# A change to a kernel

A Trainium2 kernel in raw Bass. Each change is traced through the code before it is run; then its result is given, and at the end why.

## The inputs

From the reference program:

~~~python
D_MODEL = 1024
BATCH = 1
SEQ = 1024
DEPTH = 1
D_MIX = D_MODEL
D_LRU = D_MIX // 2
LRU_BLOCKS = 8
LRU_BLOCK = D_LRU // LRU_BLOCKS
LRU_C = 8.0
CONV_W = 4
CONV_LEFT = 2
N_ATT_HEADS = 4
D_ATT = D_MIX - D_LRU
HEAD_DV = D_ATT // N_ATT_HEADS
HEAD_DK = HEAD_DV // 2
QK_W = N_ATT_HEADS * 2 * HEAD_DK
D_IN_PROJ = 2 * D_LRU + 2 * QK_W + D_ATT
SPLITS = [D_LRU, 2 * D_LRU, 2 * D_LRU + QK_W, 2 * D_LRU + 2 * QK_W]
N_BUCKETS = 32
MAX_DISTANCE = 128
Q_BLOCK = 128
N_EXPERTS = 16
EC_FACTOR = 2
D_FF_EXPERT = D_MODEL
EPS = 1e-6
D_PLE = 256
D_MIX_2 = 2 * D_MODEL
D_SSM = D_MIX_2 // 2
D_CONF = D_MIX_2 - D_SSM
SSM_HEAD_DIM = 64
SSM_HEADS = D_SSM // SSM_HEAD_DIM
SSM_GROUPS = 2
SSM_HPG = SSM_HEADS // SSM_GROUPS
SSM_STATE = 128
SSM_CONV_K = 4
CHUNK = 128
CONF_K = 31
LN_EPS = 1e-5
RMS_EPS = 1e-5
COLS = (D_SSM,
        D_SSM,
        SSM_GROUPS * SSM_STATE,
        SSM_GROUPS * SSM_STATE,
        SSM_HEADS,
        2 * D_CONF,
        D_CONF)
def setup_inputs(seed=0):
    out = dict(first_inputs(seed))
    for name, value in second_inputs(seed + 1).items():
        if name != "x":
            out[name + "_2"] = value
    return out
def setup_inputs(seed=0):
    import zlib
    import numpy as np
    out = dict(_drawn_inputs(seed))
    spreads = {}
    factors = {'lru_b_a': 2.707,
     'g_q': 8.0,
     'g_k': 8.0,
     'lambda_qk': 4.237,
     'g_attn_out': 6.791,
     'rel_bias': 4.001,
     'g_norm2': 3.363}
    for name, (base, spread) in spreads.items():
        noise = np.random.default_rng([zlib.crc32(name.encode()), seed]).standard_normal(out[name].shape)
        drawn = base * np.exp(spread * noise) if base else spread * noise
        out[name] = jnp.asarray(drawn.astype(out[name].dtype))
    for name, factor in factors.items():
        out[name] = (out[name] * factor).astype(out[name].dtype)
    return out
~~~

## The kernel

This version passes the check below. Parts that the changes do not touch are left out, as marked.

~~~python
import math
import numpy as np
import concourse.bass as bass
from concourse import mybir
from contextlib import ExitStack
F32 = mybir.dt.float32
F32R = mybir.dt.float32r
U32 = mybir.dt.uint32
ALU = mybir.AluOpType
ACT = mybir.ActivationFunctionType
AX = mybir.AxisListType
P = 128
D = 1024
S = 1024
KD = D // P
NT = S // P
HALF = 512
EPS = 1e-6
NLRU = 4
HEADS = 4
DK = 64
NB = 32
NEAR = 3 * P
BIAS_W = (NT - 1) * P + S
LAM_INIT = 0.8 - 0.6 * math.exp(0.0)
# ... lines 26 to 40 left out
def program(nc, A, one_hot, out):
    def dram(name, shape):
        return nc.dram_tensor(name, shape, F32, kind="Internal").ap()
    bias_rows = dram("bias_rows", (HEADS, P * HALF))
# ... lines 45 to 57 left out
    U_GATE1 = len(units)
# ... lines 59 to 84 left out
    with ctx:
# ... lines 86 to 88 left out
        def sem(name, kept=False):
            s = nc.alloc_semaphore(name=name)
            if not kept:
                first_block_sems.append(s)
            return s
# ... lines 94 to 99 left out
        def rounded(name, first, shape):
            return nc.alloc_sbuf_tensor_at(name, shape, F32R, offset=ARENA + first * 4096)
        ident = sb("ident", [P, P])
        ones = sb("ones", [P, P])
# ... lines 104 to 109 left out
        Q = ctx.enter_context(nc.psum_tensor("Q", [P, 8, HALF], F32))
        def tiles(first, count=1, width=1024):
            a = arena[:, first * 1024:first * 1024 + count * width]
            return a.rearrange("p (k n) -> p k n", k=count) if count > 1 else a
        def bank2(pair):
            return Q[:, 2 * pair:2 * pair + 2, :].rearrange("p a b -> p (a b)")
# ... lines 116 to 132 left out
        qk_gain = small_cols(2)
        lam_in = small_cols(4)
        lam_pr = small_cols(4)
        lam = small_cols(2)
# ... lines 137 to 141 left out
        eps_col = small_cols(1)
# ... lines 143 to 159 left out
        def v_link(ins):
            counts["v"] += 1
            ins.then_inc(v_done, 1)
            nc.vector.wait_ge(v_done, counts["v"])
# ... lines 164 to 167 left out
        def g_link(ins):
            counts["g"] += 1
            ins.then_inc(g_done, 1)
            nc.gpsimd.wait_ge(g_done, counts["g"])
        def log1p(link, out, e, s, s2):
            link(nc.vector.tensor_scalar_add(s, e, 2.0))
            link(nc.vector.reciprocal(s, s))
            link(nc.vector.tensor_tensor(s, s, e, ALU.mult))
            link(nc.vector.tensor_tensor(s2, s, s, ALU.mult))
            link(nc.vector.tensor_scalar(out, s2, 2.0 / 15, 2.0 / 13, ALU.mult, ALU.add))
# ... lines 178 to 207 left out
        def unit(pe, u):
            pe.wait_ge(w_ready[u % NU], unit_level(u))
            return ring[u % NU]
        def moe_slot(s):
            return W[:, s, :].rearrange("p (k n) -> p k n", k=4) if s < NU else tiles(26 + 4 * (s - NU), 4)
        x_sb = tiles(0, 8)
# ... lines 214 to 220 stand in the diff
        row_cols = tiles(14)[:, 0:3 * KD]
        mod_cols = tiles(14)[:, 3 * KD:5 * KD]
        c_in = sem("c_in")
        row_in = sem("row_in")
        mod_in = sem("mod_in")
        small_in = sem("small_in")
# ... lines 227 to 231 left out
        for i in range(6):
            used_at[U_GATE1 + i] = (mod_mm, 5 + i)
# ... lines 234 to 245 left out
        def bc_row(v, n):
            return v.rearrange("(o n) -> o n", o=1).broadcast_to((P, n))
        def mod_product(pe, w, bank):
            for k in range(KD // GROUPS):
                for g in range(GROUPS):
                    kg = KD // GROUPS * g + k
                    ins = nc.tensor.matmul(Q[P // 4 * g:P // 4 * g + P // 4, bank, :], c_bc[:, kg], w[:, kg],
                                           start=k == 0, stop=k == KD // GROUPS - 1)
            ins.then_inc(mod_mm, 1)
        def small_loads(queue):
# ... lines 256 to 258 left out
            for j in range(4):
                col(conv_w[:, NLRU * j:NLRU * j + NLRU], A["conv_w"][0, j, 0].rearrange("(m p) -> p m", p=P))
            col(conv_b, A["conv_b"][0].rearrange("(m p) -> p m", p=P))
# ... lines 262 to 273 left out
        with nc.Block() as block:
# ... lines 275 to 283 left out
            def _(act):
                act.dma_start(c_col, A["c"][0].rearrange("(k p) -> p k", p=P), allow_slow_non_contiguous=True).then_inc(c_in, 16)
                act.dma_start(row_stack[0:2 * KD], A["b_mod"][0, 0:2 * D].rearrange("(m p) -> m p", p=P)).then_inc(row_in, 16)
                act.dma_start(row_stack[2 * KD:], A["g_norm1"][0].rearrange("(m p) -> m p", p=P)).then_inc(row_in, 16)
# ... lines 288 to 304 left out
            def _(pool):
# ... lines 306 to 310 left out
                nc.gpsimd.memset(eps_col, EPS).then_inc(consts, 1)
# ... lines 312 to 317 left out
            def _(dve):
# ... lines 319 to 329 left out
                for t in range(NT):
# ... lines 331 to 333 left out
                    if t % 2:
                        dve.wait_ge(tr_mm, t)
                        nc.vector.tensor_copy(hT[:, :, P * (t - 1):P * t],
                                              bank2(0).rearrange("p (k n) -> p k n", k=KD)).then_inc(tr_even, 1)
# ... lines 338 to 376 left out
        qk = tiles(24, 8)
# ... lines 378 to 416 left out
        with nc.Block() as block:
            @block.sync
            def _(sync):
                sync.wait_ge(h_scaled, KD)
                for d in range(2):
                    for g, name in enumerate(("lru_w_a", "lru_w_x")):
                        for half in range(2):
                            src = A[name][0, d].rearrange("(b two) c n -> two c b n", two=2)[half]
                            sync.dma_start(gate_w[DK * half:DK * half + DK, 2 * d + g], src).then_inc(gate_in, 16)
# ... lines 426 to 487 left out
            def _(dve):
                def scaled(k):
                    nc.vector.tensor_scalar(h_whole[:, k], hT[:, k], mod_cols[:, KD + k:KD + k + 1],
                                            mod_cols[:, k:k + 1], ALU.mult, ALU.add).then_inc(h_scaled, 1)
# ... lines 492 to 495 left out
                def in_rest(f):
                    dve.wait_ge(in_high_ready, f + 1)
                    src, high, low = feature_parts(f) if f < FEATURES else v_parts(f - FEATURES)
                    nc.vector.tensor_tensor(low, src, high.bitcast(F32), ALU.subtract).then_inc(in_low_ready, 1)
                def copy_x(m):
                    dve.wait_ge(proj_mm, m + 1)
                    nc.vector.tensor_copy(x_lru[:, m, LEFT:LEFT + S], bank2(m)).then_inc(proj_v, 1)
# ... lines 503 to 515 left out
                def recurrence(j):
# ... lines 517 to 519 left out
                    nc.vector.scalar_tensor_tensor(t_r, t_r, 1.0, t_t, ALU.add, ALU.mult).then_inc(ratio_ready, 1)
# ... lines 521 to 576 left out
            def _(act):
                def h_first(k):
                    act.wait_ge(h_scaled, k + 1)
                    nc.scalar.activation(h1_high[:, k], h_whole[:, k], ACT.Copy).then_inc(h1_high_ready, 1)
                def in_first(f):
# ... lines 582 to 590 left out
                    nc.scalar.activation(high, src, ACT.Copy).then_inc(in_high_ready, 1)
                def evacuate(f):
                    n = feature_at(f)
                    act.wait_ge(proj_mm, n + 1)
                    if f < 8:
                        nc.scalar.activation(z_gelu[f - 4], bank2(n % 4), ACT.Gelu_apprx_tanh).then_inc(proj_s, 1)
                    else:
                        nc.scalar.activation(qk[:, f - 8], bank2(n % 4), ACT.Copy).then_inc(proj_s, 1)
                def gates(j):
# ... lines 600 to 602 left out
                    for g, dst in enumerate((t_r, t_i)):
# ... lines 604 to 606 left out
                        nc.scalar.activation(dst, bank2(n % 4), ACT.Sigmoid, bias=lru_b[:, b0:b0 + 1])\
# ... lines 608 to 610 left out
                    nc.scalar.activation(t_a, t_r, ACT.Exp, scale=c8[:, c0:c0 + 1])
                    nc.scalar.activation(t_t, t_r, ACT.Tanh, scale=c8n[:, c0:c0 + 1])
                    nc.scalar.activation(t_r, t_r, ACT.Exp, scale=c16[:, c0:c0 + 1]).then_inc(gates_ready, 1)
# ... lines 614 to 623 left out
                nc.scalar.activation(e_, e_, ACT.Exp, scale=-1.0).then_inc(lam_exp, 1)
                for f in (5, 6):
                    in_first(f)
                for j in range(STEPS):
# ... lines 628 to 631 left out
                    nc.scalar.activation(t_r, t_r, ACT.Sqrt).then_inc(root_ready, 1)
# ... lines 633 to 639 left out
        hot = tiles(6)[0:NB, 0:HALF]
        table_bc = tiles(7)[0:NB, 0:HEADS * P].rearrange("b (h p) -> b h p", h=HEADS)
        bias_near = [tiles(14 + h // 2)[:, HALF * (h % 2):HALF * (h % 2) + HALF] for h in range(HEADS)]
        bias_all = arena[:, 16 * 1024:16 * 1024 + HEADS * BIAS_W].rearrange("p (h n) -> p h n", h=HEADS)
        hot_in, table_ready = sem("hot_in"), sem("table_ready")
        near_mm, near_ready = sem("near_mm"), sem("near_ready")
# ... lines 646 to 654 stand in the diff
        def y_rest(dve, m):
# ... lines 656 to 662 stand in the diff
        part_ready = sem("part_ready")
        row_mm = sem("row_mm")
        mod_added = sem("mod_added")
        scale_made = sem("scale_made")
        def mod_half(u):
            return mod_rows[u - u % 2][:, HALF * (u % 2):HALF * (u % 2) + HALF]
        with nc.Block() as block:
# ... lines 670 to 687 stand in the diff
                    ins = nc.gpsimd.affine_select(out=a, in_=a, compare_op=ALU.is_equal, fill=0.0, base=base,
                                                  pattern=pattern, channel_multiplier=per_row)
                    ins.then_inc(masks, 1)
# ... lines 691 to 710 stand in the diff
                        pe.wait_ge(mod_added, i)
# ... lines 712 to 742 stand in the diff
                    act.wait_ge(mod_mm, 5 + i)
# ... lines 744 to 766 stand in the diff
                    m = mod_half(4 + i)
                    dve.wait_ge(row_mm, i + 1)
                    nc.vector.tensor_tensor(m, Q[:, 4, :], m, ALU.add).then_inc(mod_added, 1)
                for h in range(HEADS):
                    ins = nc.vector.tensor_copy(table_bc[:, h], table_h[0:NB, h:h + 1].broadcast_to((NB, P)))
                ins.then_inc(table_ready, 1)
                nc.vector.tensor_tensor(lam_pr[0:DK, 0:2], lam_in[0:DK].rearrange("p (a b) -> p a b", b=2)[:, :, 0],
                                        lam_in[0:DK].rearrange("p (a b) -> p a b", b=2)[:, :, 1],
# ... lines 775 to 807 stand in the diff
        score_mm = sem("score_mm")
        max_ready = sem("max_ready")
        exp_ready = sem("exp_ready")
        w_row = sem("w_row")
        wT_mm, wT_ready = sem("wT_mm"), sem("wT_ready")
        pv_mm, o_ready = sem("pv_mm"), sem("o_ready")
        v_att = sem("v_att")
        o_rows = tiles(24, HEADS).rearrange("p h (t n) -> p h t n", t=NT)
        o_square = tiles(23)[:, HALF:HALF + P]
        o_ssq, o_inv = (arena[:, 38 * 1024 + HEADS * NT * j:38 * 1024 + HEADS * NT * (j + 1)] for j in range(2))
        SPARE = (U_OUT + 2) % NU
        W1_EARLY = rounded("out_high1", 10, [P, KD // 2, HALF])
# ... lines 820 to 824 left out
        def out_first(act, n, k):
            act.wait_ge(w_ready[(U_OUT + n) % NU], unit_level(U_OUT + n))
            src, high, _ = out_parts(n, k)
            nc.scalar.activation(high, src, ACT.Copy).then_inc(out_high_ready, 1)
        def out_rest(dve, n, k):
            dve.wait_ge(out_high_ready, KD * n + k + 1)
            src, high, low = out_parts(n, k)
            nc.vector.tensor_tensor(low, src, high.bitcast(F32), ALU.subtract).then_inc(out_low_ready, 1)
        SPLIT_AT = 20
        with nc.Block() as block:
            @block.tensor
            def _(pe):
                def scores(i):
                    h, t = divmod(i, NT)
                    for j in range(2):
                        if i:
                            pe.wait_ge(max_ready, 2 * (i - 1) + j + 1)
                        rows = slice(DK * j, DK * j + DK)
                        for half in range(2):
                            ins = nc.tensor.matmul(Q[:, 2 * j + half, :], qk[rows, h, P * t:P * t + P],
                                                   qk[rows, 4 + h, HALF * half:HALF * half + HALF],
# ... lines 846 to 873 left out
            def _(dve):
                def maxima(i):
                    h, t = divmod(i, NT)
                    bias = bias_all[:, h, P * (NT - 1 - t):P * (NT - 1 - t) + S]
# ... lines 878 to 941 left out
        att_high, att_low = rounded("att_high", 28, [P, HEADS, S]), rounded("att_low", 24, [P, HEADS, S])
# ... lines 943 to 964 left out
                                                                         "aff_tr", "affT_ready"))
        top_ready, top_tr, top_kept = sem("top_ready"), sem("top_tr"), sem("top_kept")
        late_part = tiles(0)[:, 0:HALF]
        late_row = tiles(1)
        late_row_ready = sem("late_row_ready")
        uses(U_OUT, out_mm, NT, 2)
# ... lines 971 to 976 stand in the diff
                for t in range(NT):
                    sync.wait_ge(x2_ready, t + 1)
                    sync.dma_start(tokens_acc[P * t:P * t + P], x2[:, t]).then_inc(x2_stored, 16)
                    sync.wait_ge(h2_ready, t + 1)
                    sync.dma_start(ffn_in[P * t:P * t + P], h2[t % 4]).then_inc(h2_stored, 16)
# ... lines 982 to 988 left out
            def _(pe):
                def three(n, t, k):
                    bank, at = Q[:, (NT * n + t) % 4, :], slice(P * t, P * t + P)
# ... lines 992 to 1013 left out
                def turn(t):
# ... lines 1015 to 1017 left out
                    else:
                        pe.wait_ge(att_low_ready, HEADS)
# ... lines 1020 to 1068 left out
            def _(act):
                nc.scalar.activation(o_inv, o_ssq, ACT.Sqrt, bias=eps_col, scale=1.0 / P).then_inc(osq_ready, 1)
                for m in range(2, NLRU):
                    nc.scalar.activation(y_high[m][:], y_lru[:, m], ACT.Copy).then_inc(ylru_high_ready, 1)
# ... lines 1073 to 1091 left out
                nc.scalar.activation(aff_pair, aff_pair, ACT.Exp).then_inc(exped, 1)
                for i in range(2):
# ... lines 1094 to 1096 left out
                    nc.scalar.activation(late_part, Q[:, 0, :], ACT.Copy).then_inc(part_ready, 1)
# ... lines 1098 to 1101 left out
            def _(pool):
                for i in range(2):
                    m = mod_half(10 + i)
                    pool.wait_ge(late_row_ready, i + 1)
                    nc.gpsimd.tensor_tensor(m, m, late_row[:, HALF * i:HALF * i + HALF], ALU.add)
            @block.vector
            def _(dve):
                def add_mix(n, t):
                    i = NT * n + t
                    dve.wait_ge(out_mm, i + 1)
                    half = slice(HALF * n, HALF * n + HALF)
# ... lines 1113 to 1117 left out
                    ins = nc.vector.tensor_tensor(x2[:, t, half], x2[:, t, half], gated[i % 2], ALU.add)
# ... lines 1119 to 1123 left out
                def head_rest(h):
                    dve.wait_ge(att_high_ready, h + 1)
                    nc.vector.scalar_tensor_tensor(att_low[:, h], bank2(2 + h % 2), go_col,
                                                   att_high[:, h].bitcast(F32), ALU.mult, ALU.subtract)\
                        .then_inc(att_low_ready, 1)
                dve.wait_ge(osq_ready, 1)
                v_link(nc.vector.reciprocal(o_inv, o_inv))
# ... lines 1131 to 1136 left out
                head_rest(1)
                scale_head(3)
                head_rest(2)
                head_rest(3)
                for k in range(KD // 2):
                    out_rest(dve, 1, k)
# ... lines 1143 to 1150 stand in the diff
                    v_link(nc.vector.reciprocal(rstd[:, t:t + 1], rstd[:, t:t + 1]))
                    if t >= 4:
                        dve.wait_ge(h2_stored, 16 * (t - 3))
                        dve.wait_ge(h2_tr, t - 3)
                    v_link(nc.vector.scalar_tensor_tensor(h2[t % 4], x2[:, t], rstd[:, t:t + 1], SCALE2,
                                                          ALU.mult, ALU.mult))
                    nc.vector.tensor_tensor(h2[t % 4], h2[t % 4], SHIFT2, ALU.add).then_inc(h2_ready, 1)
# ... lines 1158 to 1162 left out
                nc.vector.tensor_tensor(aff, raw, top.broadcast_to((P, 2, HT, E)), ALU.subtract).then_inc(shifted, 1)
                dve.wait_ge(exped, 1)
                v_link(nc.vector.tensor_reduce(total, aff, AX.X, ALU.add))
                v_link(nc.vector.reciprocal(total, total))
# ... lines 1167 to 1180 left out
                v_link(nc.vector.tensor_tensor(best_f, top_f[0:E], late_f, ALU.subtract))
                v_link(nc.vector.tensor_tensor(best_f, best_f, early, ALU.mult))
                nc.vector.tensor_tensor(best_f, best_f, late_f, ALU.add).then_inc(top_ready, 1)
# ... lines 1184 to 1187 left out
        x_high, x_low = rounded("x_high", 4, [P, KD, P]), rounded("x_low", 5, [P, KD, P])
        h_high, h_low = rounded("h_high", 6, [P, KD, P]), rounded("h_low", 7, [P, KD, P])
        NB_C = 4
        w_high = [rounded(f"w_high{j}", f, [P, 2, D]) for j, f in enumerate((8, 10, 14, 16))]
        w_low = [rounded(f"w_low{j}", f, [P, 2, D]) for j, f in enumerate((18, 20, 22, 24))]
# ... lines 1193 to 1220 left out
        with nc.Block() as block:
# ... lines 1222 to 1296 left out
            def _(act):
                def rounded_turn(dst):
                    return nc.scalar.activation(dst[:], bank2(3).rearrange("p (k n) -> p k n", k=KD), ACT.Copy)
                def high(r, j):
# ... lines 1301 to 1304 left out
                    nc.scalar.activation(split_of(r, j)[0][:], chunk_src(r, j), ACT.Copy).then_inc(high_ready, 1)
                def silu(r, first=False):
# ... lines 1307 to 1309 left out
                    nc.scalar.activation(silu_a, bank2(0), ACT.Silu).then_inc(sa_ready, 1)
# ... lines 1311 to 1342 left out
            def _(dve):
                def low(r, j):
                    wh, wl = split_of(r, j)
                    dve.wait_ge(high_ready, nth(r, j) + 1)
                    nc.vector.tensor_tensor(wl[:], chunk_src(r, j), wh[:].bitcast(F32), ALU.subtract).then_inc(low_v, 1)
# ... lines 1348 to 1405 left out
            def _(pool):
# ... lines 1407 to 1412 left out
                def scatter(e):
# ... lines 1414 to 1416 left out
                    nc.gpsimd.indirect_dma_start(
                        out=tokens_acc, out_offset=bass.IndirectOffsetOnAxis(ap=idx[:, e:e + 1], axis=0),
                        in_=y_e, in_offset=None, compute_op=ALU.add).then_inc(y_added, 16)
# ... lines 1420 to 1446 left out
        with nc.Block() as block:
# ... lines 1448 to 1461 left out
            def _(act):
                act.dma_start(emb_g, bc_row(A["ln_emb_g_2"], D)).then_inc(vec_in, 16)
                act.dma_start(emb_b, bc_row(A["ln_emb_b_2"], D)).then_inc(vec_in, 16)
# ... lines 1465 to 1482 left out
                for t in range(NT):
                    act.wait_ge(emb_var, t + 1)
                    nc.scalar.activation(rstd[:, t:t + 1], mv[:, 1:2], ACT.Sqrt, bias=eps5_col).then_inc(emb_root, 1)
# ... lines 1486 to 1506 left out
            def _(dve):
                def low_part(t):
                    dve.wait_ge(emb_T, t + 1)
                    cols_t = slice(P * t, P * t + P)
                    nc.vector.tensor_tensor(hT_low[:, :, cols_t], bank2(t % 2).rearrange("p (k n) -> p k n", k=KD),
                                            hT_high[:, :, cols_t].bitcast(F32), ALU.subtract).then_inc(emb_T_low, 1)
                dve.wait_ge(vec_in, 32)
                for t in range(NT):
# ... lines 1515 to 1523 left out
                    nc.vector.scalar_tensor_tensor(xt[:, t], xt[:, t], rstd[:, t:t + 1], emb_b,
                                                   ALU.mult, ALU.add).then_inc(emb_ready, 1)
# ... lines 1526 to 1607 left out
        with nc.Block() as block:
# ... lines 1609 to 1671 left out
            def _(act):
# ... lines 1673 to 1676 left out
                def high_part(i):
# ... lines 1678 to 1683 left out
                    nc.scalar.activation(high, src, ACT.Copy).then_inc(split_high, 1)
                def squares():
                    act.wait_ge(in2_mm, place["mean", 0] + 1)
                    for k in range(KD):
# ... lines 1688 to 1690 left out
                        nc.scalar.activation(conf_sq[k % 2], conf[:, k], ACT.Square).then_inc(sq_ready2, 1)
                def conf_silu(k):
                    act.wait_ge(conf_scaled, k + 1)
                    nc.scalar.activation(conf[:, k], conf[:, k], ACT.Silu, bias=vecs[:, k, 38:39],
                                         scale=vecs[:, k, 37:38]).then_inc(conf_act, 1)
                nc.scalar.activation(dt_cols[:, 1:2], dt_cols[:, 1:2], ACT.Exp).then_inc(rate_ready, 1)
                for todo, what in act_list:
                    if todo == "high":
                        high_part(what)
                        if what == DT_AT + 3:
                            act.wait_ge(dt_folded, 16 * NT)
                            s_link(nc.scalar.activation(dt_e, dt_f, ACT.Abs))
                            nc.scalar.activation(dt_e, dt_e, ACT.Exp, scale=-1.0).then_inc(dt_exp, 1)
                        if what == DT_AT + 4:
                            act.wait_ge(seg_shift, 1)
                            nc.scalar.activation(dt_q, dt_q, ACT.Exp, scale=-1.0).then_inc(seg_e, 1)
# ... lines 1707 to 1755 left out
            def _(dve):
# ... lines 1757 to 1768 left out
                def gated_value(what):
# ... lines 1770 to 1772 left out
                    nc.vector.scalar_tensor_tensor(u_sb[:, m % U_HELD], bank2(n % 4), vecs[:, m, 40:41],
                                                   sig, ALU.add, ALU.mult).then_inc(in2_v, 1)
# ... lines 1775 to 1796 left out
                def low_part(i):
                    src, high, low = split_of2(i)
                    dve.wait_ge(split_high, i + 1)
                    nc.vector.tensor_tensor(low, src, high.bitcast(F32), ALU.subtract).then_inc(split_low, 1)
# ... lines 1801 to 1844 left out
                for k in range(KD):
                    nc.vector.scalar_tensor_tensor(conf[:, k], bank2(n % 4), -1.0 / D, conf[:, k],
                                                   ALU.mult, ALU.add).then_inc(centred, 1)
# ... lines 1848 to 1885 left out
        with nc.Block() as block:
# ... lines 1887 to 1958 left out
            def _(act):
                for i in range(STEPS):
                    c, g = divmod(i, 2)
                    if g == 0:
# ... lines 1963 to 1965 left out
                        nc.scalar.activation(turned[c % 2], Q[:, 2, 0:256], ACT.Copy).then_inc(turned_ready, 1)
# ... lines 1967 to 1975 left out
                    nc.scalar.activation(grown[i % 3], bank2(2), ACT.Exp).then_inc(grown_ready, 1)
                    act.wait_ge(relu_ready, i + 1)
                    nc.scalar.activation(decayed[i % 3], decayed[i % 3], ACT.Exp, scale=-1.0).then_inc(decay_ready, 1)
# ... lines 1979 to 1983 left out
            def _(dve):
# ... lines 1985 to 2033 left out
                def update(i):
                    c, g = divmod(i, 2)
                    if c < NT - 1:
# ... lines 2037 to 2041 left out
                        nc.vector.tensor_tensor(sg, sg, Q[:, 7, :], ALU.add).then_inc(state_ready, 1)
# ... lines 2043 to 2097 left out
        def root_2(act, t):
            act.wait_ge(var2, t + 1)
            nc.scalar.activation(rstd[:, t:t + 1], mv[:, 1:2], ACT.Sqrt, bias=eps5_col).then_inc(root2_, 1)
        with nc.Block() as block:
            @block.sync
            def _(sync):
# ... lines 2104 to 2106 left out
                for dst, v in ((b_out, A["b_out_2"][0]), (ln1_g, A["ln1_g_2"][0])):
                    sync.dma_start(dst, bc_row(v, D)).then_inc(rows_in, 16)
                send_units(sync, U_OUT2 + 2)
                rows_of = h_emb.rearrange("(t p) d -> p t d", p=P)
                sync.wait_ge(ysum_ready, 2)
                for t in (0, 4):
                    sync.dma_start(res[:, t:t + 3], rows_of[:, t:t + 3]).then_inc(res_in[0], 16)
                sync.wait_ge(ysum_mm, 1)
                for t in (3, 7):
                    sync.dma_start(res[:, t], rows_of[:, t]).then_inc(res_in[1], 16)
                sync.wait_ge(res_scaled, NT)
                sync.dma_start(ln1_b, bc_row(A["ln1_b_2"][0], D)).then_inc(ln1_b_in, 16)
                send_units(sync, U_OUT2 + 4)
                sync.dma_start(p_sb, A["p_2"][0, 0].rearrange("(t p) q -> p t q", p=P)).then_inc(p_in, 16)
                sync.dma_start(w_ple, A["w_ple_proj_2"][0].rearrange("(k p) n -> p k n", p=P)).then_inc(tail_in, 16)
                for dst, v in ((ln2_g, A["ln2_g_2"][0]), (ln2_b, A["ln2_b_2"][0])):
                    sync.dma_start(dst, bc_row(v, D)).then_inc(tail_in, 16)
# ... lines 2124 to 2129 left out
            def _(pool):
                for s in range(1, 6):
                    slot = home_of(U_OUT2 + s)
                    for k in range(KD):
                        src, low, high = ring[slot][:, k], ring_low[:, slot, k], unit_high[s % 2][:, k].bitcast(F32)
                        pool.wait_ge(unit_high_ready, KD * s + k + 1)
                        nc.gpsimd.tensor_tensor(low, src, high, ALU.subtract).then_inc(unit_low_ready, 1)
# ... lines 2137 to 2220 left out
            def _(act):
                def unit_high_part(s):
# ... lines 2223 to 2227 left out
                    if s in (2, 3):
                        for k in range(KD):
                            ins = nc.scalar.activation(ring[slot][:, k], ring[slot][:, k], ACT.Copy,
                                                       scale=vecs[:, k, 39:40])
# ... lines 2232 to 2245 left out
                for b in range(KD):
                    act.wait_ge(gated_y, b + 1)
                    nc.scalar.activation(z_sb[:, b], y_ssm[:, b], ACT.Square).then_inc(ysq_ready, 1)
# ... lines 2249 to 2256 left out
                for t in range(NT):
                    act.wait_ge(var1, t + 1)
                    nc.scalar.activation(rstd[:, t:t + 1], mv[:, 1:2], ACT.Sqrt, bias=eps5_col).then_inc(root1, 1)
# ... lines 2260 to 2265 left out
                for i in range(2 * NT):
                    if i == 2:
                        act.wait_ge(p_tr, 1)
                        for j in range(2):
                            nc.scalar.activation(pT[:, j], bank2(j), ACT.Copy).then_inc(pT_ready, 1)
# ... lines 2271 to 2280 left out
            def _(dve):
                def normed(t, g, b, var, root, ready):
                    norm_stats(t, res[:, t])
                    nc.vector.tensor_copy(mx[:, 0:1], mv[:, 0:1]).then_inc(var, 1)
                    dve.wait_ge(root, t + 1)
# ... lines 2286 to 2291 left out
                def first_low(k):
                    dve.wait_ge(unit_high_ready, k + 1)
                    slot = home_of(U_OUT2)
                    nc.vector.tensor_tensor(ring_low[:, slot, k], ring[slot][:, k], unit_high[0][:, k].bitcast(F32),
                                            ALU.subtract).then_inc(first_low_ready, 1)
# ... lines 2297 to 2310 left out
                def y_low_part(t):
                    dve.wait_ge(y_high_ready, t + 1)
                    nc.vector.tensor_tensor(y_low[:, :, tile_cols(t)], y_ssm[:, :, tile_cols(t)],
                                            y_high[:, :, tile_cols(t)].bitcast(F32), ALU.subtract).then_inc(y_low_ready, 1)
# ... lines 2315 to 2338 left out
                for s in range(2):
# ... lines 2340 to 2351 left out
                    if s == 0:
                        dve.wait_ge(yroot_ready, 1)
                        nc.vector.reciprocal(y_rs, y_rs).then_inc(y_scaled, 1)
                y_low_part(NT - 1)
                dve.wait_ge(y_scaled, 1)
                for i, (s, t) in enumerate(y_order):
                    half = slice(HALF * (s - 2), HALF * (s - 2) + HALF)
                    for g in range(2):
# ... lines 2360 to 2362 left out
                        nc.vector.scalar_tensor_tensor(res[:, t, half], Q[:, 4 + j % 4, :],
                                                       y_rs[:, NT * g + t:NT * g + t + 1], res[:, t, half],
                                                       ALU.mult, ALU.add).then_inc(res_part, 1)
# ... lines 2366 to 2412 left out
~~~

## The check

Each version is built for the chip and then run in the instruction-level simulator with its race detector on. The run must end, and the outputs must be finite and agree with the reference within bounds. A version can fail by a data race, a semaphore race, a deadlock, NaN or inf, wrong values, a read of memory that it has not written, or a refusal by the build. The simulator fills memory that was never written with NaN and refuses most reads of bytes that still belong to an earlier tile. The race detector takes semaphore waits and drains, with what follows from them, as order. Queue order serves between TensorE's matmuls and transposes, except in the row-tile case below; on another engine it does not order a compute instruction's write after an earlier compute instruction's read, whatever the distance. It also counts as data races, when nothing orders them, two engines on one PSUM bank and 32-partition quadrant, reads included; two matmuls from different row tiles of one tiling mode into one bank and quadrant; and two Pool instructions in which different Q7 cores both read or both write the same 16 partitions, the cores being counted from each operand's start partition. A wait on an engine's compute instruction covers its earlier compute instructions. Most reads of SBUF or PSUM bytes last written under another tensor's name are refused, padding included.

## Change 1, to the kernel above

~~~diff
--- before.py
+++ after.py
@@ -214,7 +214,7 @@
         hT = tiles(16, 8)
         GATE1, SHIFT2, SCALE2, GATE2 = (tiles(t) for t in (12, 32, 33, 13))
         mod_rows = {4: GATE1, 6: SHIFT2, 8: SCALE2, 10: GATE2}
-        gain2 = tiles(3)
+        gain2 = tiles(2)
         GROUPS = 4
         mod_part = [tiles(8), tiles(9)]
         row_stack = tiles(11)[0:3 * KD, 0:P]
@@ -646,9 +646,17 @@
         bias_sent, bias_in = sem("bias_sent"), sem("bias_in")
         lam_ready, lam_mm, lam_e = sem("lam_ready"), sem("lam_mm"), sem("lam_e")
         sq_ready, sum_mm, root_q, qk_normed = sem("sq_ready"), sem("sum_mm"), sem("root_q"), sem("qk_normed")
-        VECS = 2 * 8
-        qk_sum = tiles(5)[:, 0:8 * VECS].rearrange("p (b r) -> p b r", b=8)
-        qk_spread = tiles(4)[0:VECS].rearrange("r (b p) -> r b p", b=8)
+        VECS = 2 * HEADS
+        qk_sum = tiles(5)[:, 0:HEADS * VECS].rearrange("p (b r) -> p b r", b=HEADS)
+        spread_whole = tiles(4)[:, 0:HALF]
+        qk_spread = rounded("qk_spread", 4, [P, 2, HEADS, P])[:, 1]
+        qk_parts = rounded("qk_parts", 3, [P, S])
+        sum_bank = (6, 2)
+        def rows_of(g):
+            return slice(DK * g, DK * g + VECS)
+        def rest_of(g):
+            return slice(DK * g + 32, DK * g + 32 + VECS)
+        parts_high, parts_low, mask_ready = sem("parts_high"), sem("parts_low"), sem("mask_ready")
         y_high = [rounded(f"ylru_high{m}", t, [P, S]) for m, t in enumerate((6, 7, 8, 9))]
         y_low = rounded("ylru_low", 34, [P, NLRU, S])
         ylru_high_ready, ylru_low_ready = sem("ylru_high_ready"), sem("ylru_low_ready")
@@ -656,7 +664,7 @@
             dve.wait_ge(ylru_high_ready, m + 1)
             nc.vector.tensor_tensor(y_low[:, m], y_lru[:, m], y_high[m][:].bitcast(F32), ALU.subtract)\
                 .then_inc(ylru_low_ready, 1)
-        qk_rows = tiles(2)[0:VECS]
+        qk_rows = tiles(2)
         masks, rows_inv, spread_mm = sem("masks"), sem("rows_inv"), sem("spread_mm")
         part_sb = tiles(5)[:, HALF:]
         gain2_in = sem("gain2_in")
@@ -670,18 +678,9 @@
             @block.sync
             def _(sync):
                 sync.dma_start(hot, one_hot).then_inc(hot_in, 16)
-                sync.dma_start(gain2, bc_row(A["g_norm2"][0], D)).then_inc(gain2_in, 16)
                 for u in mod_rows:
                     sync.dma_start(mod_rows[u], bc_row(A["b_mod"][0, HALF * u:HALF * u + D], D)).then_inc(mod_in, 16)
-                for h in range(HEADS):
-                    sync.wait_ge(near_ready, h + 1)
-                    sync.dma_start(bias_rows[h].rearrange("(p n) -> p n", p=P), bias_near[h]).then_inc(bias_sent, 16)
-                sync.wait_ge(bias_sent, 16 * HEADS)
-                for h in range(HEADS):
-                    skewed = bias_rows[h, P:].rearrange("(p n) -> p n", n=HALF - 1)[:, 0:NEAR]
-                    sync.dma_start(bias_all[:, h, 6 * P:6 * P + NEAR], skewed).then_inc(bias_in, 16)
                 send_units(sync, U_GATE2)
-                sync.wait_ge(bias_in, 16 * HEADS)
             @block.gpsimd
             def _(pool):
                 def choose(a, base, pattern, per_row):
@@ -691,20 +690,24 @@
                     made.append(1)
                     pool.wait_ge(masks, len(made))
                 made = []
-                for a in (qk_sum, qk_spread):
-                    g_link(nc.gpsimd.memset(a, 1.0))
-                choose(qk_sum[0:DK], 0, [[-2, 8], [1, VECS]], 0)
-                choose(qk_sum[DK:P], -1, [[-2, 8], [1, VECS]], 0)
-                choose(qk_spread.rearrange("r b (two p) -> r b two p", two=2), 0, [[-2, 8], [-1, 2], [0, DK]], 1)
+                g_link(nc.gpsimd.memset(qk_sum, 1.0))
+                g_link(nc.gpsimd.memset(spread_whole, 1.0))
+                choose(qk_sum[0:DK], 0, [[-2, HEADS], [1, VECS]], 0)
+                choose(qk_sum[DK:P], -1, [[-2, HEADS], [1, VECS]], 0)
+                for g in range(4):
+                    choose(spread_whole[32 * g:32 * g + 32].rearrange("r (b two p) -> r b two p", b=HEADS, two=2), 0,
+                           [[-2, HEADS], [-1, 2], [0, DK]], 1)
+                nc.gpsimd.memset(qk_parts[:].bitcast(F32), 0.0).then_inc(masks, 1)
+                for h in range(HEADS):
+                    pool.wait_ge(near_ready, h + 1)
+                    pool.dma_start(bias_rows[h].rearrange("(p n) -> p n", p=P), bias_near[h]).then_inc(bias_sent, 16)
+                pool.wait_ge(bias_sent, 16 * HEADS)
+                for h in range(HEADS):
+                    skewed = bias_rows[h, P:].rearrange("(p n) -> p n", n=HALF - 1)[:, 0:NEAR]
+                    pool.dma_start(bias_all[:, h, 6 * P:6 * P + NEAR], skewed).then_inc(bias_in, 16)
+                pool.wait_ge(bias_in, 16 * HEADS)
             @block.tensor
             def _(pe):
-                pe.wait_ge(hot_in, 16)
-                pe.wait_ge(table_ready, 1)
-                for h in range(HEADS):
-                    nc.tensor.matmul(Q[:, h, :], table_bc[:, h], hot, start=True, stop=True).then_inc(near_mm, 1)
-                pe.wait_ge(lam_ready, 1)
-                nc.tensor.matmul(Q[:, 4, 0:2], ones[0:DK, :], lam_pr[0:DK, 0:2], start=True, stop=True)\
-                    .then_inc(lam_mm, 1)
                 def row_product(i):
                     pe.wait_ge(part_ready, i + 1)
                     if i:
@@ -712,31 +715,51 @@
                     else:
                         pe.wait_ge(lam_e, 1)
                     nc.tensor.matmul(Q[:, 4, :], group_row, part_sb, start=True, stop=True).then_inc(row_mm, 1)
-                pe.wait_ge(masks, 3)
+                def next_vector(i):
+                    row_product(i)
+                    if i < 5:
+                        mod_product(pe, unit(pe, U_GATE1 + i + 1), 5)
+                def sums(g):
+                    for b in range(HEADS):
+                        n = HEADS * g + b
+                        pe.wait_ge(sq_ready, n + 1)
+                        for half in range(2):
+                            ins = nc.tensor.matmul(Q[rows_of(g), sum_bank[g] + half, :], qk_sum[:, b],
+                                                   tiles(n % 2)[:, HALF * half:HALF * half + HALF],
+                                                   start=b == 0, stop=b == HEADS - 1)
+                        ins.then_inc(sum_mm, 1)
+                        if b % 2:
+                            next_vector(2 * g + b // 2)
+                def spread(g):
+                    pe.wait_ge(parts_low, g + 1)
+                    span = slice(DK * g, DK * g + 32 + VECS)
+                    for b in range(HEADS):
+                        n = HEADS * g + b
+                        if n >= 2:
+                            pe.wait_ge(qk_normed, n - 1)
+                        for half in range(2):
+                            ins = nc.tensor.matmul(Q[:, 6 * (n % 2) + half, :], qk_spread[span, b],
+                                                   qk_parts[span, HALF * half:HALF * half + HALF],
+                                                   start=True, stop=True)
+                        ins.then_inc(spread_mm, 1)
                 mod_product(pe, unit(pe, U_GATE1), 5)
-                for b in range(8):
-                    pe.wait_ge(sq_ready, b + 1)
-                    for half in range(2):
-                        ins = nc.tensor.matmul(Q[0:VECS, 6 + half, :], qk_sum[:, b],
-                                               tiles(b % 2)[:, HALF * half:HALF * half + HALF],
-                                               start=b == 0, stop=b == 7)
-                    ins.then_inc(sum_mm, 1)
-                    if b % 2:
-                        row_product(b // 2)
-                        mod_product(pe, unit(pe, U_GATE1 + b // 2 + 1), 5)
-                row_product(4)
-                mod_product(pe, unit(pe, U_GATE1 + 5), 5)
+                pe.wait_ge(lam_ready, 1)
+                nc.tensor.matmul(Q[:, 4, 0:2], ones[0:DK, :], lam_pr[0:DK, 0:2], start=True, stop=True)\
+                    .then_inc(lam_mm, 1)
+                pe.wait_ge(masks, 2)
+                sums(0)
+                pe.wait_ge(hot_in, 16)
+                pe.wait_ge(table_ready, 1)
+                for h in range(HEADS):
+                    nc.tensor.matmul(Q[:, h, :], table_bc[:, h], hot, start=True, stop=True).then_inc(near_mm, 1)
+                pe.wait_ge(near_ready, HEADS)
+                sums(1)
+                pe.wait_ge(masks, 7)
+                pe.wait_ge(mask_ready, 1)
+                spread(0)
+                next_vector(4)
                 row_product(5)
-                pe.wait_ge(mod_added, 6)
-                pe.wait_ge(near_ready, HEADS)
-                pe.wait_ge(rows_inv, 1)
-                for b in range(8):
-                    if b >= 4:
-                        pe.wait_ge(qk_normed, b - 3)
-                    for half in range(2):
-                        ins = nc.tensor.matmul(Q[:, 2 * (b % 4) + half, :], qk_spread[:, b],
-                                               qk_rows[:, HALF * half:HALF * half + HALF], start=True, stop=True)
-                    ins.then_inc(spread_mm, 1)
+                spread(1)
             @block.scalar
             def _(act):
                 def part(i):
@@ -744,23 +767,44 @@
                     if i:
                         act.wait_ge(row_mm, i)
                     nc.scalar.activation(part_sb, Q[:, 5, :], ACT.Copy).then_inc(part_ready, 1)
-                for b in range(8):
-                    if b >= 2:
-                        act.wait_ge(sum_mm, b - 1)
-                    nc.scalar.activation(tiles(b % 2), qk[:, b], ACT.Square).then_inc(sq_ready, 1)
-                    if b == 0:
-                        act.wait_ge(lam_mm, 1)
-                        nc.scalar.activation(lam_pr[:, 2:4], Q[:, 4, 0:2], ACT.Exp).then_inc(lam_e, 1)
-                    if b % 2:
-                        part(b // 2)
+                def square(n):
+                    if n >= 2:
+                        act.wait_ge(sum_mm, n - 1)
+                    nc.scalar.activation(tiles(n % 2), qk[:, n], ACT.Square).then_inc(sq_ready, 1)
+                def root(g):
+                    act.wait_ge(sum_mm, HEADS * (g + 1))
+                    nc.scalar.activation(qk_rows[rows_of(g)],
+                                         Q[rows_of(g), sum_bank[g]:sum_bank[g] + 2, :].rearrange("p a b -> p (a b)"),
+                                         ACT.Sqrt, bias=eps_col[rows_of(g)], scale=1.0 / DK).then_inc(root_q, 1)
+                def high_rows(g):
+                    act.wait_ge(rows_inv, g + 1)
+                    nc.scalar.activation(qk_parts[rows_of(g)], qk_rows[rows_of(g)], ACT.Copy).then_inc(parts_high, 1)
+                square(0)
+                square(1)
+                act.wait_ge(lam_mm, 1)
+                nc.scalar.activation(lam_pr[:, 2:4], Q[:, 4, 0:2], ACT.Exp).then_inc(lam_e, 1)
+                part(0)
+                square(2)
+                square(3)
+                act.wait_ge(masks, 6)
+                nc.scalar.activation(qk_spread, spread_whole.rearrange("r (b p) -> r b p", b=HEADS), ACT.Copy)\
+                    .then_inc(mask_ready, 1)
+                part(1)
+                root(0)
+                for n in range(HEADS, 2 * HEADS):
+                    square(n)
+                    if n == HEADS + 1:
+                        act.wait_ge(masks, 7)
+                        part(2)
+                part(3)
+                high_rows(0)
+                root(1)
                 act.wait_ge(near_mm, HEADS)
                 for m in range(2):
                     nc.scalar.activation(y_high[m][:], y_lru[:, m], ACT.Copy).then_inc(ylru_high_ready, 1)
-                act.wait_ge(sum_mm, 8)
-                nc.scalar.activation(qk_rows, bank2(3)[0:VECS], ACT.Sqrt, bias=eps_col[0:VECS], scale=1.0 / DK)\
-                    .then_inc(root_q, 1)
                 for i in (4, 5):
                     part(i)
+                high_rows(1)
             @block.vector
             def _(dve):
                 def added(i):
@@ -775,33 +819,46 @@
                                         ALU.mult).then_inc(lam_ready, 1)
                 nc.vector.tensor_scalar_mul(qk_gain[:, 0:1], qk_gain[:, 0:1], DK ** -0.5)
                 v_link(nc.vector.tensor_scalar_mul(go_col, go_col, 1.0 - LAM_INIT))
+                def invert(g):
+                    dve.wait_ge(root_q, g + 1)
+                    nc.vector.reciprocal(qk_rows[rows_of(g)], qk_rows[rows_of(g)]).then_inc(rows_inv, 1)
+                def low_rows(g):
+                    dve.wait_ge(parts_high, g + 1)
+                    nc.vector.tensor_tensor(qk_parts[rest_of(g)], qk_rows[rows_of(g)],
+                                            qk_parts[rows_of(g)].bitcast(F32), ALU.subtract).then_inc(parts_low, 1)
+                def norm(n):
+                    dve.wait_ge(spread_mm, n + 1)
+                    nc.vector.scalar_tensor_tensor(qk[:, n], qk[:, n], qk_gain[:, n // HEADS:n // HEADS + 1],
+                                                   bank2(3 * (n % 2)), ALU.mult, ALU.mult).then_inc(qk_normed, 1)
+                dve.wait_ge(lam_e, 1)
+                v_link(nc.vector.tensor_tensor(lam[:, 0:1], lam_pr[:, 2:3], lam_pr[:, 3:4], ALU.subtract))
+                v_link(nc.vector.tensor_scalar_add(lam[:, 0:1], lam[:, 0:1], LAM_INIT))
+                dve.wait_ge(mod_in, 4 * 16)
+                added(0)
+                added(1)
                 for h in range(HEADS):
                     dve.wait_ge(near_mm, h + 1)
                     nc.vector.tensor_copy(bias_near[h], Q[:, h, :]).then_inc(near_ready, 1)
+                invert(0)
+                added(2)
+                added(3)
+                low_rows(0)
                 dve.wait_ge(near_ready, HEADS)
                 for h in range(HEADS):
                     nc.vector.tensor_copy(bias_all[:, h, 0:6 * P], bias_near[h][:, 0:1].broadcast_to((P, 6 * P)))
                     nc.vector.tensor_copy(bias_all[:, h, 6 * P + NEAR:],
                                           bias_near[h][:, HALF - 1:HALF].broadcast_to((P, 6 * P)))
-                dve.wait_ge(lam_e, 1)
-                v_link(nc.vector.tensor_tensor(lam[:, 0:1], lam_pr[:, 2:3], lam_pr[:, 3:4], ALU.subtract))
-                v_link(nc.vector.tensor_scalar_add(lam[:, 0:1], lam[:, 0:1], LAM_INIT))
-                dve.wait_ge(mod_in, 4 * 16)
-                for i in range(4):
-                    added(i)
+                    if h == 1:
+                        invert(1)
+                added(4)
+                for n in range(HEADS):
+                    norm(n)
                 for m in range(2):
                     y_rest(dve, m)
-                dve.wait_ge(root_q, 1)
-                nc.vector.reciprocal(qk_rows, qk_rows).then_inc(rows_inv, 1)
-                for i in (4, 5):
-                    added(i)
-                dve.wait_ge(gain2_in, 16)
-                dve.wait_ge(mod_added, 6)
-                nc.vector.scalar_tensor_tensor(SCALE2, SCALE2, 1.0, gain2, ALU.add, ALU.mult).then_inc(scale_made, 1)
-                for b in range(8):
-                    dve.wait_ge(spread_mm, b + 1)
-                    nc.vector.scalar_tensor_tensor(qk[:, b], qk[:, b], qk_gain[:, b // 4:b // 4 + 1], bank2(b % 4),
-                                                   ALU.mult, ALU.mult).then_inc(qk_normed, 1)
+                low_rows(1)
+                added(5)
+                for n in range(HEADS, 2 * HEADS):
+                    norm(n)
         TURNS = HEADS * NT
         score = [[tiles(14), tiles(15)], [tiles(4), tiles(5)], [tiles(2), tiles(3)]]
         wT = [tiles(0).rearrange("p (k n) -> p k n", k=NT), tiles(1).rearrange("p (k n) -> p k n", k=NT)]
@@ -971,6 +1028,7 @@
         with nc.Block() as block:
             @block.sync
             def _(sync):
+                sync.dma_start(gain2, bc_row(A["g_norm2"][0], D)).then_inc(gain2_in, 16)
                 sync.dma_start(tiles(16, 8), A["x"][0].rearrange("(t p) d -> p t d", p=P)).then_inc(x_again, 16)
                 sync.dma_start(router_w[:], A["w_router"][0].rearrange("(k p) e -> p k e", p=P),
                                allow_slow_non_contiguous=True).then_inc(router_in, 16)
@@ -1143,8 +1201,11 @@
                 dve.wait_ge(x_again, 16)
                 for t in range(NT):
                     add_mix(0, t)
+                dve.wait_ge(gain2_in, 16)
+                nc.vector.scalar_tensor_tensor(SCALE2, SCALE2, 1.0, gain2, ALU.add, ALU.mult).then_inc(scale_made, 1)
                 for k in range(KD // 2, KD):
                     out_rest(dve, 1, k)
+                dve.wait_ge(scale_made, 1)
                 for t in range(NT):
                     add_mix(1, t)
                     dve.wait_ge(root2, t + 1)
~~~

### Trace

1. Hunks in order.
 - gain2: tile 3 to tile 2.
 - Block setup: VECS 16 to 8; qk_sum [P,4,8] in tile 5; spread_whole in the first half of tile 4; F32R qk_spread in its second half; F32R qk_parts in tile 3; sum banks (6,2); new semaphores parts_high, parts_low, mask_ready.
 - qk_rows: all partitions of tile 2.
 - sync: gain2 load and bias DMAs removed.
 - Pool: six masks, a memset of qk_parts, and the bias DMAs.
 - PE: reordered into sums(0), near, sums(1), spread(0), next_vector(4), row_product(5), spread(1).
 - ACT and DVE: reordered to match, with qk normalisation in two groups of four.
 - Output block: gain2 load on sync, and the SCALE2 product on DVE with two waits.

2. Storage. `rounded("qk_spread", 4, [P, 2, HEADS, P])[:, 1]` is 2·4·128·4 = 4096 bytes, and index 1 is bytes 2048–4095 of tile 4. spread_whole is bytes 0–2047, so they are disjoint. ACT writes qk_spread under its own name before PE's `pe.wait_ge(mask_ready, 1)`. qk_parts is memset through its own bitcast.

3. Is every row of the spread operand written? span is 0:40 and 64:104. Rows 0–7 come from ACT, 32–39 from DVE, 8–31 from the Pool memset. In spread_whole, rows 8–31 of each 32 satisfy row − 2b − two ≠ 0 (2b + two is at most 7), so they are zero. ACT passes masks ≥ 7 at n = 5 before high_rows(0), so the memset precedes the row writes, and PE waits for masks 7 itself. Closed.

4. masks arithmetic. choose runs 2 + 4 times, and the memset makes 7. PE's 2 covers both halves of qk_sum; ACT's 6 covers the four spread slices. Pool waits after each choose, so the values are exact.

5. Operands. low_rows reads qk_rows and qk_parts, both starting at 64g, and writes at 64g + 32: its two SBUF inputs share a start quadrant, which is what the Trainium skill asks in its Vector engine page. sums(1) outputs at partition 64, a legal column tile; the spread rows start at 0 or 64.

6. PSUM. sums(0) uses banks 6,7; sums(1) uses 2,3 after `pe.wait_ge(near_ready, HEADS)`, so DVE's near copies have finished there. root(0) reads 6,7 before spread(0) writes them, through root_q, rows_inv, parts_high and parts_low. Spread pairs alternate 0,1 and 6,7; n = 4 waits for qk_normed 3, that is norm(2) on the same pair, and this also separates the two row tiles. No conflict appears.

7. Progress, first trips. PE: mod_product (mod_mm 5), lam product, then sums(0). ACT: squares 0 and 1, lam_mm 1, lam_e 1, part(0). PE: after b = 1, next_vector(0) runs row_product(0), giving row_mm 1, and mod_mm 6. ACT: squares 2 and 3, the mask copy, part(1) on mod_mm 6 and row_mm 1, root(0) at sum_mm 4. PE: after b = 3, next_vector(1) needs part_ready 2 and mod_added 1, and gives row_mm 2, mod_mm 7. DVE passes added(0) and added(1). The near products follow, and the DVE copies give near_ready 4.

8. Middle. ACT: squares 4 and 5, part(2) on mod_mm 7 and row_mm 2. PE in sums(1): next_vector(2) gives row_mm 3, mod_mm 8; square 6 needs sum_mm 5 and square 7 needs sum_mm 6, both available; next_vector(3) gives row_mm 4, mod_mm 9. DVE: invert(0) on root_q 1, added(2) on row_mm 3, added(3) on row_mm 4. ACT: part(3), high_rows(0), giving parts_high 1. DVE: low_rows(0), giving parts_low 1. ACT: root(1) on sum_mm 8, root_q 2. All of this moves.

9. Can spread(0) then finish? PE has made exactly four row products: `next_vector(2 * g + b // 2)` yields 0,1 and 2,3. So row_mm = 4. PE passes masks 7, mask_ready 1 and parts_low 1. n = 0 and n = 1 need no wait, so spread_mm = 2. At n = 2, `pe.wait_ge(qk_normed, n - 1)` asks for qk_normed ≥ 1.

10. Who makes qk_normed 1? Only norm(0) on DVE. DVE's order after low_rows(0) is: bias_all copies with invert(1) after h = 1 (root_q 2, satisfied), then `added(4)`, then `for n in range(HEADS): norm(n)`. added(4) opens with `dve.wait_ge(row_mm, i + 1)`, hence row_mm ≥ 5. The fifth increment comes from row_product(4), called by `next_vector(4)`, which stands after `spread(0)` in PE's stream. PE waits for DVE's norm(0), and DVE waits for PE's row_product(4).

11. Could another increment break the cycle? row_mm is raised in this block only by row_product's matmul; mod_product raises mod_mm. ACT reaches part(4) with mod_mm 9 and row_mm 4 and supplies part_ready 5, but PE never gets to the wait for it. Waits hold their own instruction streams, so neither norm(0) nor row_product(4) can pass. No data or timing alters the counts.

12. Remaining places. Pool's bias DMAs wait on near_ready and bias_sent and write columns 768–1151 of each head, while DVE writes the others: disjoint. The later gain2 load has its wait before the SCALE2 product, and scale_made is waited on before the first use printed. Other uses of tile 2 in that block are in left-out lines.

13. Weighing. The storage, mask and PSUM checks on the printed lines close. The PE–DVE cycle at n = 2 of spread(0) is certain on every schedule and sits ahead of the output block. The forecast is a deadlock, with PE on qk_normed ≥ 1 and DVE on row_mm ≥ 5.

Verdict before the run: it deadlocks (chance of passing: 2 in 100).

### Result

The version deadlocked.

~~~text
DeadlockException: Deadlock detected!
simulate(): machine quiescent with 25 timeline(s) still parked — deadlock:
  core 0 I-2131: parked on SemWait { wait: SyncWait { sync_type: semaphore, id: 157, ant_name: Some("qk_normed"), wait_mode: sem_ge_imm, wait_value: Some(1), wait_reg: None }, receive_overhead_ns: 29 }
  core 0 I-2209: parked on SemWait { wait: SyncWait { sync_type: semaphore, id: 117, ant_name: Some("mod_mm"), wait_mode: sem_ge_imm, wait_value: Some(10), wait_reg: None }, receive_overhead_ns: 4 }
  core 0 I-2261: parked on SemWait { wait: SyncWait { sync_type: semaphore, id: 168, ant_name: Some("row_mm"), wait_mode: sem_ge_imm, wait_value: Some(5), wait_reg: None }, receive_overhead_ns: 7 }
[cut]
~~~

## Trying a fix

Steps 9 to 11 found it: `qk_normed` at 1 is PE in `spread(0)`, `row_mm` at 5 is DVE in `added(4)`, and `mod_mm` at 10 is ACT in `part(5)`, starved behind them. The message is cut. `added(4)` must follow the first four norms; PE's printed order can stay.

~~~diff
--- before.py
+++ after.py
@@ -851,7 +851,7 @@
                     if h == 1:
                         invert(1)
-                added(4)
                 for n in range(HEADS):
                     norm(n)
+                added(4)
                 for m in range(2):
                     y_rest(dve, m)
~~~

The four norms need only `spread_mm` 1 to 4, so `spread(0)` ends and `next_vector(4)` gives `row_mm` 5 and `mod_mm` 10. Then `added(4)` gives `mod_added` 5 for `row_product(5)`, and `part(5)` and `high_rows(1)` free `low_rows(1)`. `added(5)` already precedes the second norms correctly, since `row_product(5)` precedes `spread(1)`. No count or space changes. The remaining risk is a hidden fault in the output block, where left-out lines may use tile 2, or in the rounded operands. Chance of passing: 84 in 100.

The patched version passed the check.

The run confirms that the reordering ends the deadlock and that nothing hidden behind it fails; the patched version was not run on a chip. The patch cures the cycle and keeps the change's two groups. One claim is too strong: "`added(4)` must follow the first four norms". By `pe.wait_ge(qk_normed, n - 1)`, n = 3 asks for 2, so following `norm(1)` would do. Moving PE's `next_vector(4)` ahead of `spread(0)` is another place to mend.

## Why change 1 failed

Two streams that signal each other both ways need orders that agree: neither may wait for an increment that the other issues only after a wait for something later in the first stream.

Before the change, PE issued all row products and waited for `mod_added` 6 before spreading, and DVE ran `added(4)` and `added(5)` before normalising, so the orders agreed.

The rule comes from the code's waits. The Trainium skill's page on debugging hangs lists unsatisfiable semaphore waits as a cause, so a chip should hang too; not run.

The trace in hindsight. The forecast was right. Steps 9 and 10 decided it and hold, and the message bears out both values. Step 11 lets ACT get through `part(4)`, which fits, since `part(5)` is ACT's next one. Step 12 left other uses of tile 2 to lines not printed; the patched version passed with that placement. The repair touches none of the storage, mask and PSUM lines that steps 2 to 6 checked.

To carry over. When a change moves work between two engine streams that signal each other both ways, list each stream's waits and increments in order and check that none waits for an increment the other issues only after a wait for something this one does later.
